# A change to a kernel

A Trainium2 kernel in raw Bass. Each change is traced through the code before it is run; then its result is given, and at the end why.

## The inputs

From the reference program:

~~~python
D_MODEL = 1024
BATCH = 1
SEQ = 256
DEPTH = 2
HEAD_DIM = 64
BRANCH_WIDTH = D_MODEL
N_BRANCH = 3
SSM_INNER = BRANCH_WIDTH
SSM_HEAD_DIM = 64
SSM_HEADS = SSM_INNER // SSM_HEAD_DIM
SSM_GROUPS = 4
SSM_HEADS_PER_GROUP = SSM_HEADS // SSM_GROUPS
SSM_STATE = 128
SSM_CONV_DIM = SSM_INNER + 2 * SSM_GROUPS * SSM_STATE
CONV_WIDTH = 4
SSD_CHUNK = 128
SWA_HEADS = BRANCH_WIDTH // HEAD_DIM
SWA_KV_HEADS = 4
SWA_GROUP = SWA_HEADS // SWA_KV_HEADS
SWA_WINDOW = 128
SWA_BLOCK = 128
FOX_HEADS = BRANCH_WIDTH // HEAD_DIM
FOX_BLOCK = 128
ROPE_THETA = 10000.0
NORM_EPS = 1e-6
IN_SIZES = (SSM_CONV_DIM, SSM_INNER, SSM_HEADS,
            SWA_HEADS * HEAD_DIM, SWA_KV_HEADS * HEAD_DIM, SWA_KV_HEADS * HEAD_DIM, BRANCH_WIDTH,
            FOX_HEADS * HEAD_DIM, FOX_HEADS * HEAD_DIM, FOX_HEADS * HEAD_DIM, FOX_HEADS, BRANCH_WIDTH,
            N_BRANCH * D_MODEL)
N_IN = sum(IN_SIZES)
DEPTH_2 = 1
MEM_LEN = 256
SSM_WIDTH = 512
SSM_GROUP = 16
SSM_STATE_2 = 64
def setup_inputs(seed=0):
    out = dict(first_inputs(seed))
    for name, value in second_inputs(seed + 1).items():
        if name != "x":
            out[name + "_2"] = value
    return out
def setup_inputs(seed=0):
    import zlib
    import numpy as np
    out = dict(_drawn_inputs(seed))
    spreads = {}
    factors = {'sinks': 3.731,
     'g_mem_2': 8.0,
     'lam_re_2': 64.0,
     'log_dt_2': 173.504,
     'c_im_2': 28.816,
     'g_q_2': 26.126,
     'g_k_2': 35.378,
     'g_qm_2': 6.594,
     'g_km_2': 7.961,
     'b_group_2': 52.976,
     'b_expert_2': 36.951,
     'lam_im_2': 8.0,
     'b_re_2': 8.0,
     'b_im_2': 8.0,
     'c_re_2': 8.0,
     'w_glu_2': 4.385,
     'g_ffn_2': 6.909}
    for name, (base, spread) in spreads.items():
        noise = np.random.default_rng([zlib.crc32(name.encode()), seed]).standard_normal(out[name].shape)
        drawn = base * np.exp(spread * noise) if base else spread * noise
        out[name] = __import__('jax').numpy.asarray(drawn.astype(out[name].dtype))
    for name, factor in factors.items():
        out[name] = (out[name] * factor).astype(out[name].dtype)
    return out
~~~

## The kernel

This version passes the check below. Parts that the changes do not touch are left out, as marked.

~~~python
from contextlib import ExitStack
from dataclasses import dataclass
import numpy as np
import concourse.bass as bass
from concourse import mybir
F32 = mybir.dt.float32
F32R = mybir.dt.float32r
BF16 = mybir.dt.bfloat16
I32 = mybir.dt.int32
ALU = mybir.AluOpType
ACT = mybir.ActivationFunctionType
AX = mybir.AxisListType.X
ADD, SUB, MUL, MAX, MIN = ALU.add, ALU.subtract, ALU.mult, ALU.max, ALU.min
P = 128
D = 1024
S = 256
T = S // P
KD = D // P
TURNS = 0.15915494309189535
ROUND = 12582912.0
PI, HALF_PI = 3.1415925, 1.5707963267948966
TWO_PI = (6.28125, 0.0019350051879882812, 3.019916050561733e-07)
LATER, STRUCK = 1e37, -1e38
LAYERS = 2
AHEAD = 3
PK = 2
CH = 512
EPS = 1e-6
NEG = -1e30
XBC, ZA, DT, KV, ZB = 0, 2048, 3072, 4112, 4624
QB, CQ, CK, CV, CF, CZ, GATES = 3088, 5648, 6672, 7696, 8720, 8736, 9760
N_IN = GATES + 3 * D
HEADS, HD = 16, 64
KVH = 4
GROUPS, RPG = 4, 4
CONV_W = 4
U2, Q2, KVI2, QM2, GATES2 = 0, 512, 1024, 1476, 1988
N_IN2 = GATES2 + 3 * D
SG, SH, SN = 32, 16, 64
ST = SG * SN // P
TOPK = min(256, S // 4)
EXP, FF = 32, 512
NGRP, EPG = 4, 8
MORE = 3
BLOCKS = EXP + MORE
PAIRS = (BLOCKS + 1) // 2
UNITS_OF = 12
# ... lines 48 to 55 stand in the diff
MEMORY = [1, 1, 1] + [1] * 6 + [1]
SSM = [1] + [1, 2] * 4 + [1, 1]
UNITS = [(t, h) for t in range(T) for q in range(0, HEADS, 4) for h in (q, q + 1)]
UNITS_DSA = [(t, h) for t in range(T) for q in range(0, 8, 4) for h in (q, q + 1)]
UNITS_MEM = [(t, h) for t in range(T) for h in range(0, 4, 2)]
def weave(main, side, n_main, shares):
    total, due, given = sum(shares), 0, 1
    next(main)
    for share in shares:
        next(side)
        due += share
        while given < n_main and given * total < due * n_main:
            next(main)
            given += 1
    for _ in main:
        pass
def run(steps):
    for _ in steps:
        pass
def chain(*parts):
    for p in parts:
        yield from p
def bc(ap, n):
    return ap.unsqueeze(2).to_broadcast([ap.shape[0], ap.shape[1], n])
class Awaited:
    def __init__(self):
        self.n = {}
    def __call__(self, sem, by=1):
        self.n[sem.name] = self.n.get(sem.name, 0) + by
        return self.n[sem.name]
class Own:
    def __init__(self, engine, sem):
        self.engine, self.sem, self.n = engine, sem, {}
        self.last = None
    def did(self, inst, sem=None, value=None):
        sem = self.sem if sem is None else sem
        if value is None:
            value = self.n.get(sem.name, 0) + 1
        self.n[sem.name] = value
        inst.then_inc(sem, 1)
        self.last = (sem, value)
    def prev(self):
        sem, value = self.last
        self.engine.wait_ge(sem, value)
class Banks:
    def __init__(self, slots):
        self.slots, self.at = slots, 0
    def turn(self):
        self.at += 1
        return self.slots[(self.at - 1) % len(self.slots)]
@dataclass
class Split:
    tag: tuple
    src: object
    pair: tuple
    n_k: int
    ready: object = None
    heads: object = None
    col0: object = None
    order: int = 0
@dataclass
class Chunk:
    name: tuple
    lhs: tuple
    src: object
    n_k: int
    n: int
    out: str
    dst: object = None
    scale: object = None
    bias: object = None
    first: bool = False
    split: object = None
    needs: object = None
    memory: bool = False
def build(nc, d, out):
    ctx = ExitStack()
    with ctx:
# ... lines 134 to 153 left out
        var_made, abs_made, max_made, sink_sum, conv_made, ya_made, soft_in, angle_made, rad_in, gelu_in, scaled_made = (
            sem(n) for n in ("var_made", "abs_made", "max_made", "sink_sum", "conv_made", "ya_made", "soft_in", "angle_made", "rad_in", "gelu_in", "scaled_made"))
# ... lines 156 to 176 left out
        small = sb("small", 1792)
# ... lines 178 to 205 left out
        dtr, fr_, dt, adt, z_a, q_a, lf, z_f, q_f = (tok(stat(32)) for _ in range(9))
# ... lines 207 to 222 left out
        dt_bias, a_log, d_skip, sinks, f_bias = (rows[:, 16 * i:16 * i + 16] for i in range(5))
# ... lines 224 to 274 left out
        for l in range(LAYERS):
# ... lines 276 to 282 left out
            e["window"] = (cols_of(("cf", l), w, CF, 16, fr_, 0) + cols_of(("cq", l), w, CQ, D, cq, 0, scale=HD ** -0.5)
# ... lines 284 to 368 left out
        def tensor_program(e):
# ... lines 370 to 379 left out
            def await_drained(key):
                b, n = acc[key]
                e.wait_ge(drained[b], n)
# ... lines 383 to 750 left out
            for l in range(LAYERS):
# ... lines 752 to 754 left out
                weave(dense(L[l]["mamba"]), mamba(l), n_pieces(L[l]["mamba"]), MAMBA)
                weave(dense(L[l]["window"]), window(l), n_pieces(L[l]["window"]), WINDOW)
# ... lines 757 to 783 left out
        def vector_program(v):
# ... lines 785 to 791 left out
            def await_drained(key):
                b, n = acc[key]
                v.wait_ge(drained[b], n)
            def tt(out_, a, b, op, sem=None, value=None):
                o.did(v.tensor_tensor(out_, a, b, op), sem, value)
            def ts(out_, a, s1, s2, op0, op1=None, sem=None, value=None):
                o.did(v.tensor_scalar(out_, a, s1, s2, op0) if op1 is None else v.tensor_scalar(out_, a, s1, s2, op0, op1), sem, value)
            def stt(out_, a, s1, b, op0, op1, sem=None, value=None):
                o.did(v.scalar_tensor_tensor(out_, a, s1, b, op0, op1), sem, value)
# ... lines 801 to 821 left out
                for t in range(T):
                    ts(dst3[:, t, :], src3[:, t, :], r[:, t:t + 1], None, MUL, sem=normed_made)
            def do_split(s):
                groups = list(groups_of(s))
                w = width_of(s)
                if s.col0 is None:
                    for g, (hi, lo), k in groups:
                        b, n, bank = await_full(("split", s.tag, g))
                        v.wait_ge(half_made, nx(half_made))
                        tt(lo, by_k(bank[:, 0:w * P], w), hi.bitcast(F32), SUB, drained[b], n)
                    return
                for g in range(len(groups) + 1):
                    if g < len(groups):
                        k = groups[g][2]
                        b, n, bank = await_full(("split", s.tag, g))
                        if g >= 2:
                            v.wait_ge(split_made, 4 * s.order - 5 + g)
                        tt(by_k(scratch[2 + g % 2][:, 0:w * P], w), by_k(bank[:, 0:w * P], w), bc(small_cols[:, s.col0 + k:s.col0 + k + w], P), MUL, drained[b], n)
                    if g:
                        hi, lo = groups[g - 1][1]
                        v.wait_ge(half_made, nx(half_made))
                        tt(lo, by_k(scratch[2 + (g - 1) % 2][:, 0:w * P], w), hi.bitcast(F32), SUB, split_made)
            def evict(c):
                for t in range(T):
                    if c.out == "silu":
                        e_t = scratch[n_silu[0] % 2]
                        n_silu[0] += 1
                        v.wait_ge(tanh_made, nx(tanh_made))
                        ts(e_t[:, 0:c.n], e_t[:, 0:c.n], 0.5, 0.5, MUL, ADD)
                        o.prev()
                        b, n, bank = await_full((c.name, t))
                        tt(c.dst(t), bank[:, 0:c.n], e_t[:, 0:c.n], MUL, drained[b], n)
                    elif c.out == "gate":
                        await_drained((c.name, t))
                        ts(scratch[2 + t][:, :], scratch[2 + t][:, :], 0.5, 0.5, MUL, ADD)
                    elif c.out == "branch":
                        b, n, bank = await_full((c.name, t))
                        o.prev()
                        if c.first:
                            tt(c.dst(t), bank[:, :], scratch[2 + t][:, :], MUL, drained[b], n)
                        else:
                            tt(scratch[2 + t][:, :], bank[:, :], scratch[2 + t][:, :], MUL, drained[b], n)
                            o.prev()
                            tt(c.dst(t), c.dst(t), scratch[2 + t][:, :], ADD, merged_ready)
                    elif c.out == "residual":
                        b, n, bank = await_full((c.name, t))
                        tt(c.dst(t), c.dst(t), bank[:, :], ADD, drained[b], n)
            def dense(chunks):
                for c in chunks:
                    if c.memory:
                        v.wait_ge(half_made, nx(half_made))
                        tt(hT[1], memT, hT[0].bitcast(F32), SUB, mem_halves)
                    if c.split is not None:
                        do_split(c.split)
                    for k0 in range(0, c.n_k, PK):
                        if k0 + PK == c.n_k:
                            evict(c)
                        yield
            def log1p_exp_neg_abs(r, x, z, q):
                stt(r, x, -1.0, x, MUL, MAX, abs_made)
                v.wait_ge(exp_abs, nx(exp_abs))
                ts(z, r, 2.0, None, ADD)
                o.prev()
                o.did(v.reciprocal(z, z))
                o.prev()
                tt(r, r, z, MUL)
                o.prev()
                tt(z, r, r, MUL)
                o.prev()
                ts(q, z, 1.0 / 17, None, MUL)
                for n in (15, 13, 11, 9, 7, 5, 3):
                    o.prev()
                    stt(q, q, 1.0 / n, z, ADD, MUL)
                o.prev()
                stt(q, q, 1.0, r, ADD, MUL)
                o.prev()
                ts(r, q, 2.0, None, MUL)
                o.prev()
# ... lines 900 to 906 stand in the diff
                        for k in range(KD):
                            c = half * KD + k
                            u, y = raw_c[half][:, k, :], conv[half][:, k, :]
                            wcol = small_cols[:, col["conv"] + w * 16 + c:col["conv"] + w * 16 + c + 1]
                            if w == 3:
                                ts(y, u, wcol, small_cols[:, col["conv_b"] + c:col["conv_b"] + c + 1], MUL, ADD)
                            else:
                                sh = 3 - w
                                v.wait_ge(*tap[k])
# ... lines 916 to 921 stand in the diff
                    tt(R[half][:, :], R[half][:, :], R[3 + half][:, :], MUL, conv_ready)
                    yield
                yield
                v.wait_ge(in_rows, 16 * (l + 1))
                await_drained(((("dt", l), 0), 1))
                tt(dtr, dtr, dt_bias.unsqueeze(1).to_broadcast([P, T, 16]), ADD)
                o.prev()
                log1p_exp_neg_abs(dt, dtr, z_a, q_a)
                stt(dt, dtr, 0.0, dt, MAX, ADD)
                o.prev()
                v.wait_ge(a_made, l + 1)
                stt(adt, dt, -1.0, na.unsqueeze(1).to_broadcast([P, T, 16]), MUL, MUL, adt_ready)
                await_drained(("x_tok", l, 3))
                for t in range(T):
                    tt(xdt[:, t, :].rearrange("p (h c) -> p h c", h=HEADS), x_tok[:, t, :].rearrange("p (h c) -> p h c", h=HEADS), bc(dt[:, t, :], HD), MUL)
                yield
                await_drained(("decs", l))
                o.prev()
                tt(xds.rearrange("p (h c) -> p h c", h=HEADS), xdt[:, 0, :].rearrange("p (h c) -> p h c", h=HEADS), bc(decs[:, 0:16], HD), MUL, xds_ready)
                yield
                yield
                for t in range(T):
                    b, n, bank = await_full(("cb", l, t))
                    tt(cb[:, t, :, :], bank[:, :].rearrange("p (g l) -> p g l", g=GROUPS), causal01.unsqueeze(1).to_broadcast([P, GROUPS, P]), MUL, drained[b], n)
                yield
                todo = [(t, g) for t in range(T) for g in range(GROUPS)]
                for i in range(len(todo) + 1):
                    if i < len(todo):
                        t, g = todo[i]
                        if i == 0:
                            await_full(("state", l, 2))
                        if i >= 2:
                            await_full(("seg", l, i - 2))
                        tt(seg[i % 2].rearrange("p (r k) -> p r k", r=RPG), above.unsqueeze(1).to_broadcast([P, RPG, P]),
                           bc(adt[:, t, g * RPG:(g + 1) * RPG], P), MUL, lhs_ready)
                        await_drained(("seg", l, i))
                        m3_ = dec[i % 2].rearrange("p (r l) -> p r l", r=RPG)
                        tt(m3_, m3_, cb[:, t, g, :].unsqueeze(1).to_broadcast([P, RPG, P]), MUL, m_ready)
                    if i >= 1:
                        t, g = todo[i - 1]
                        yg, xg = y_a[:, t, g * 256:(g + 1) * 256], x_tok[:, t, g * 256:(g + 1) * 256]
                        def by_r(a):
                            return a.rearrange("p (r c) -> p r c", r=RPG)
                        tt(by_r(yg), by_r(xg), bc(d_skip[:, g * RPG:(g + 1) * RPG], HD), MUL)
                        b, n, bank = await_full(("yd", l, i - 1))
                        o.prev()
                        if t == 0:
                            tt(yg, yg, bank[:, 0:256], ADD, drained[b], n)
                        else:
                            tt(yg, yg, bank[:, 0:256], ADD)
                            tt(by_r(xg), by_r(bank[:, 256:512]), bc(decs[:, 16 + g * RPG:16 + (g + 1) * RPG], HD), MUL, drained[b], n)
                            o.prev()
                            tt(yg, yg, xg, ADD)
                    yield
                o.prev()
                await_drained(((("za", l), 1), 1))
                tt(R[5][:, :], R[5][:, :], R[2][:, :], MUL, ya_made)
                v.wait_ge(ya_squared, l + 1)
                o.did(v.tensor_reduce(ss8, R[3][:, :].rearrange("p (g c) -> p g c", g=8), AX, ADD))
                o.prev()
                rsqrt(r8, ss8, 1.0 / 256, tmp8)
                y8 = R[5][:, :].rearrange("p (g c) -> p g c", g=8)
                tt(y8, y8, bc(r8, 256), MUL, y_a_ready)
                yield
            def rope(dst, src, cos, sin, heads, tmp, half=HD // 2):
                def b(a):
                    return a.unsqueeze(1).to_broadcast([P, heads, half])
                x1, x2 = src[:, :, 0:half], src[:, :, half:2 * half]
                t1, t2 = tmp[:, :, 0:half], tmp[:, :, half:2 * half]
                d1, d2 = dst[:, :, 0:half], dst[:, :, half:2 * half]
                tt(t1, x2, b(sin), MUL)
                tt(t2, x1, b(sin), MUL)
                tt(d1, x1, b(cos), MUL)
                tt(d2, x2, b(cos), MUL)
                o.prev()
                tt(d1, d1, t1, SUB)
                tt(d2, d2, t2, ADD)
                o.prev()
            def attention(tag, units, heads, dv, hs, keys_of, before, y3, stats_of, sink=None, gated=False):
                mx_all, sum_all = stats_of
                per_bank = min(CH // dv, heads)
                filled = {}
                for i in range(len(units) + 2):
                    if i < len(units):
                        t, h0 = units[i]
                        before(i, t, h0)
                        b, n, bank = await_full(("sc", tag, i))
                        c = t * heads + h0
                        mx = mx_all[:, c:c + hs + 1:hs]
                        o.did(v.tensor_reduce(mx, bank[:, 0:2 * keys_of(t)].rearrange("p (h k) -> p h k", h=2), AX, MAX))
                        o.prev()
                        if sink is not None:
                            tt(mx, mx, sink[:, h0:h0 + hs + 1:hs], MAX)
                            o.prev()
                        ts(mx, mx, -1.0, None, MUL, sem=max_made)
                    if i >= 2:
                        t, h0 = units[i - 2]
                        for j in range(2):
                            g = (t, (h0 + j * hs) // per_bank)
                            filled[g] = filled.get(g, 0) + 1
                            if filled[g] == per_bank:
                                first = g[1] * per_bank
                                finish(tag, g, t, first, i - 2, heads, dv, per_bank, y3, mx_all, sum_all, sink, gated)
                    yield
            def finish(tag, g, t, h0, unit, heads, dv, nh, y3, mx_all, sum_all, sink, gated):
                c = t * heads + h0
# ... lines 1028 to 1033 stand in the diff
                    o.prev()
                else:
                    await_drained(("sc", tag, unit))
                o.did(v.reciprocal(sm, sm))
                o.prev()
                dst = y3[:, t, h0 * dv:(h0 + nh) * dv]
                d3 = dst.rearrange("p (h c) -> p h c", h=nh)
                if gated:
                    tt(d3, d3, bc(sm, dv), MUL)
                    o.prev()
                    b, n, bank = await_full(("pv", tag) + g)
                    tt(dst, dst, bank[:, 0:nh * dv], MUL, drained[b], n)
                else:
                    b, n, bank = await_full(("pv", tag) + g)
                    tt(d3, bank[:, 0:nh * dv].rearrange("p (h c) -> p h c", h=nh), bc(sm, dv), MUL, drained[b], n)
            def window(l):
                await_drained(((("kv", l), 0), 1))
                for t in range(T):
                    rope(q_rot[:, t, :].rearrange("p (h c) -> p h c", h=HEADS), qb[:, t, :].rearrange("p (h c) -> p h c", h=HEADS),
                         cosT[:, t, :], sinT[:, t, :], HEADS, R[10][:, 0:D].rearrange("p (h c) -> p h c", h=HEADS))
                    rope(k_dup[:, t, :, 0, :], kvb[:, t, 0:256].rearrange("p (g c) -> p g c", g=KVH), cosT[:, t, :], sinT[:, t, :],
# ... lines 1055 to 1060 stand in the diff
                yield from attention(("b", l), UNITS, HEADS, HD, 2, lambda t: (t + 1) * P, lambda i, t, h0: None, y_b, att["b"], sink=sinks, gated=True)
                yield
# ... lines 1063 to 1074 stand in the diff
                        bm = lf_mats[(2 * i + j) % 4]
                        if t == 0:
                            ts(bm[:, 0:P], above, lf[:, 0, h:h + 1], None, MUL, sem=bias_mat)
                        else:
                            ts(bm[:, 0:P], above, lf[:, 0, h:h + 1], None, MUL)
                            ts(bm[:, P:3 * P], ones_gt, lf[:, 1, h:h + 1], None, MUL, sem=bias_mat)
                await_drained(((("zc", l), 1), 1))
                yield from attention(("c", l), UNITS, HEADS, HD, 2, lambda t: (t + 1) * P, mats, y_c, att["c"], gated=True)
                yield
            def sin_cos(x, n, tmp):
                ts(n, x, TURNS, ROUND, MUL, ADD)
                o.prev()
                ts(n, n, ROUND, None, SUB)
                for part in TWO_PI:
                    o.prev()
                    stt(x, n, -part, x, MUL, ADD)
                o.prev()
                ts(x, x, PI, -PI, MIN, MAX, angle_made)
                o.prev()
                stt(tmp, x, -1.0, x, MUL, MAX)
                o.prev()
                ts(tmp, tmp, -1.0, HALF_PI, MUL, ADD, angle_made)
            def prepare():
                v.wait_ge(in_pos, 32)
                o.did(v.tensor_copy(pos_f[:, :], R[10][:, 0:T + S].bitcast(I32)))
                o.prev()
                for t in range(T):
                    ts(ang[:, 32 * t:32 * t + 32], consts[:, 1024:1056], pos_f[:, t:t + 1], None, MUL)
                o.prev()
                sin_cos(ang, n2, tmp2)
                yield
                v.wait_ge(in_mem, 32)
                normalize(mem3, normed)
                for g in range(4):
                    b, n, bank = await_full(("memT", g))
                    t, k = divmod(4 * g, KD)
                    tt(memT[:, k:k + 4, t * P:(t + 1) * P], by_k(bank[:, :], 4), bc(small_cols[:, COLS2["g_mem"] + k:COLS2["g_mem"] + k + 4], P), MUL, drained[b], n)
                yield
                lre, lim = (small_cols[:, COLS2[n]:COLS2[n] + ST] for n in ("lam_re", "lam_im"))
                v.wait_ge(dt5_made, 1)
                tt(rad, lre, dt5, MUL, rad_in)
                tt(th, lim, dt5, MUL)
                o.prev()
                sin_cos(th, thn, tht)
                v.wait_ge(trig_made, 2)
                v.wait_ge(rad_made, 1)
                tt(nr, rad, c5, MUL)
                o.prev()
                ts(nr, nr, -1.0, None, ADD)
                tt(ni, rad, s5, MUL)
                tt(den, lre, lre, MUL)
                tt(tht, lim, lim, MUL)
                o.prev()
                tt(den, den, tht, ADD)
                o.prev()
                o.did(v.reciprocal(den, den))
                for dst, a1, a2, op in ((fr5, nr, ni, ADD), (fi5, ni, nr, SUB)):
                    tt(dst, a1, lre, MUL)
                    tt(tht, a2, lim, MUL)
                    o.prev()
                    tt(dst, dst, tht, op)
                    o.prev()
                    tt(dst, dst, den, MUL)
                o.prev()
                for j in range(7):
                    tt(wc[j + 1], wc[j], wc[j], MUL)
                    tt(tht, ws[j], ws[j], MUL)
                    o.prev()
                    tt(wc[j + 1], wc[j + 1], tht, SUB)
                    stt(ws[j + 1], wc[j], 2.0, ws[j], MUL, MUL)
                    o.prev()
                yield
                for half in range(2):
                    ec, es = by_k(R[half][:, :], 8), by_k(R[2 + half][:, :], 8)
                    tm = by_k(R[6][:, 0:D], 8)
                    o.did(v.memset(ec[:, :, 0:1], 1.0))
                    o.did(v.memset(es[:, :, 0:1], 0.0))
                    o.prev()
                    for j in range(8):
# ... lines 1154 to 1156 left out
                        for y, x1, x2, y1, y2, op in ((o_c, a_c, c_, a_s, s_, SUB), (o_s, a_c, s_, a_s, c_, ADD)):
# ... lines 1158 to 1164 left out
            def head_norm(x4, heads, c, gain, junk, st):
# ... lines 1166 to 1173 left out
                tt(x4, x4, gain.unsqueeze(1).to_broadcast([P, heads, c]), MUL)
# ... lines 1175 to 1233 left out
            def memory():
# ... lines 1235 to 1238 left out
                for t in range(T):
                    jv = by_h(R[8][:, 0:CH], 4)
                    for i, (x4, gain) in enumerate(((by_h(qm3[:, t, :], 4), g_qm), (by_h(kmv[:, t, 0:CH], 4), g_km))):
# ... lines 1242 to 1249 left out
                        tt(x4, x4, gain.unsqueeze(1).to_broadcast([P, 4, 128]), MUL, heads_ready)
# ... lines 1251 to 1255 left out
            def ssm():
# ... lines 1257 to 1262 left out
                def turned(k, j2):
# ... lines 1264 to 1278 left out
                    tt(vim[:, sl, :], vim[:, sl, :], tmp[:, sl, :], SUB)
                    o.prev()
                def grow(k):
                    ec, es = angle(k)
                    vre, vim = (by_k(a, 4) for a in v_at[k % 2])
                    for x, g in ((vre, gre), (vim, gim)):
                        for i in range(4):
                            o.did(v.tensor_tensor_scan(g[:, i, :], rad[:, 4 * k + i:4 * k + i + 1].to_broadcast([P, S]), x[:, i, :], 0.0, MUL, ADD))
# ... lines 1287 to 1290 left out
                    tt(vre, vre, tmp, SUB)
# ... lines 1292 to 1297 left out
                for k in range(5):
                    if k < 4:
                        turned(k, 0)
                    if k:
                        b, n, bank = await_full(("ys", k - 1))
                        dcol = small_cols[:, COLS2["d_skip"] + k - 1:COLS2["d_skip"] + k]
                        stt(ysT[:, k - 1, :], uT[:, k - 1, :], dcol, bank[:, 0:S], MUL, ADD, drained[b], n)
# ... lines 1305 to 1327 left out
            def softmax(x, red, m):
# ... lines 1329 to 1331 left out
                tt(x3_, x3_, bc(red, m), SUB, soft_in)
# ... lines 1333 to 1339 left out
            def first_of_highest(x, m, top, hot, key):
                order = consts[:, 1056:1056 + m].unsqueeze(1).to_broadcast([P, T, m])
# ... lines 1342 to 1351 left out
            def router_low():
                v.wait_ge(half_made, nx(half_made))
                tt(r_lo, R[1][:, 0:KD * (NGRP + EXP)].rearrange("p (k n) -> p k n", k=KD), r_hi.bitcast(F32), SUB, router_ready)
            def low_half(u):
                v.wait_ge(m_hi, u + 1)
                hi, lo = unit_halves(u)
                tt(lo, unit_raw(u), hi.bitcast(F32), SUB, m_lo)
            def route():
# ... lines 1360 to 1362 left out
                tt(lg3, lv[:, :, 0:NGRP], b_grp.unsqueeze(1).to_broadcast([P, T, NGRP]), ADD)
                tt(le3, lv[:, :, NGRP:NGRP + EXP], b_exp.unsqueeze(1).to_broadcast([P, T, EXP]), ADD, drained[b], n)
# ... lines 1365 to 1379 left out
                stt(ep, hot1, -2.0, ep, MUL, ADD)
                o.prev()
                first_of_highest(ep3, EPG, top2, h2, key_2)
                def over_groups(dst, mask):
                    for t in range(T):
                        tt(dst[:, t * EXP:(t + 1) * EXP].rearrange("p (g b) -> p g b", g=NGRP), mask[:, t, :].unsqueeze(1).to_broadcast([P, NGRP, EPG]),
# ... lines 1386 to 1393 left out
                for t in range(T):
                    stt(value[:, t, 0:EXP], c3[:, t, :], token_row[:, t:t + 1], s3[:, t, :], MUL, ADD)
# ... lines 1396 to 1399 left out
            def route_more():
                ts(over, count, 128.0, None, ALU.is_gt)
                o.prev()
                o.did(v.tensor_tensor_scan(rank, unit_row[:, 0:1].to_broadcast([P, EXP]), over, 0.0, MUL, ADD))
# ... lines 1404 to 1406 left out
                tt(more_hot, rank.unsqueeze(1).to_broadcast([P, MORE, EXP]), bc(unit_row[:, 0:MORE], EXP), ALU.is_equal)
                o.prev()
                wide = scratch[2][:, 0:2 * T * MORE * EXP].rearrange("p (q j e) -> p q j e", q=2 * T, j=MORE)
                tt(wide, both[:, :, 0:EXP].unsqueeze(2).to_broadcast([P, 2 * T, MORE, EXP]), more_hot.unsqueeze(1).to_broadcast([P, 2 * T, MORE, EXP]), MUL)
                narrow = scratch[3][:, 0:MORE * EXP].rearrange("p (j e) -> p j e", j=MORE)
                tt(narrow, more_hot, index_row.unsqueeze(1).to_broadcast([P, MORE, EXP]), MUL)
# ... lines 1413 to 1417 left out
                for t in range(T):
                    ts(place[:, t, EXP:BLOCKS], place[:, t, EXP:BLOCKS], 128.0, None, SUB)
            def slots_of(q):
                for t in range(T):
                    tt(slots[q % 2][:, t, :, :], unit_row.unsqueeze(1).to_broadcast([P, 2, P]), bc(place[:, t, 2 * q:2 * q + 2], P), ALU.is_equal,
# ... lines 1423 to 1432 left out
            def rows_to_store(q):
# ... lines 1434 to 1436 left out
                stt(row_i[:, 2 * q:2 * q + 2], bank[:, 0:2], -1.0, row_f, ADD, ADD, drained[b], n)
# ... lines 1438 to 1442 left out
            def moe():
# ... lines 1444 to 1453 left out
                for x in range(BLOCKS + 1):
                    for i in range(units_in(x)):
# ... lines 1456 to 1465 left out
                        if x and i == (3 if x < BLOCKS else 0):
# ... lines 1467 to 1469 left out
                            tt(lo[:, :], bank[:, :], hi[:, :].bitcast(F32), SUB, drained[b], n)
# ... lines 1471 to 1487 left out
                for t in range(T):
                    v.wait_ge(in_y[t], 16)
                    yt = R[2 + t][:, :].rearrange("p (c d) -> p c d", c=2)
                    stt(x3[:, t, :], yt[:, 0, :], top1[:, t:t + 1], x3[:, t, :], MUL, ADD)
                    o.prev()
                    stt(x3[:, t, :], yt[:, 1, :], top2[:, t:t + 1], x3[:, t, :], MUL, ADD, x_final)
# ... lines 1494 to 1497 left out
            for l in range(LAYERS):
# ... lines 1499 to 1501 left out
                weave(dense(L[l]["mamba"]), mamba(l), n_pieces(L[l]["mamba"]), MAMBA)
                weave(dense(L[l]["window"]), window(l), n_pieces(L[l]["window"]), WINDOW)
# ... lines 1504 to 1510 left out
            for t in range(T):
                stt(x3[:, t, :], x3[:, t, :], r[:, t:t + 1], R[9][:, 0:D], MUL, MUL, scaled_made)
# ... lines 1513 to 1520 left out
            tt(yT[1][:, 0:4, :], ysT, yT[0][:, 0:4, :].bitcast(F32), SUB, ys_halves)
# ... lines 1522 to 1525 left out
            for t in range(T):
                stt(normed3[:, t, :], x3[:, t, :], r[:, t:t + 1], gain_row, MUL, MUL, normed_made)
# ... lines 1528 to 1530 left out
        def scalar_program(a):
# ... lines 1532 to 1540 left out
            def await_drained(key):
                b, n = acc[key]
                a.wait_ge(drained[b], n)
# ... lines 1544 to 1620 left out
                a.copy(dst, bank).then_inc(drained[b], 1)
            def copy_blocks(key, yT_, n_k):
                w = min(4, n_k)
                for g in range(T * n_k // w):
                    t, k = divmod(g * w, n_k)
                    b, bank = await_full(key + (g,))
                    a.copy(yT_[:, k:k + w, t * P:(t + 1) * P], by_k(bank[:, 0:w * P], w)).then_inc(drained[b], 1)
            def exp_of_abs(r):
                a.wait_ge(abs_made, nx(abs_made))
                a.activation(r, r, ACT.Exp, scale=-1.0).then_inc(exp_abs, 1)
            def mamba(l):
                for half in range(2):
                    copy_blocks(("raw", l, half), raw_c[half], KD)
                    yield
                    a.wait_ge(conv_made, nx(conv_made))
                    a.activation(R[3 + half][:, :], R[half][:, :], ACT.Tanh, scale=0.5).then_inc(tanh_made, 1)
                    yield
                for g in range(4):
                    t, k = divmod(4 * g, KD)
                    b, bank = await_full(("x_tok", l, g))
                    a.copy(x_tok[:, t, k * P:(k + 4) * P], bank[:, :]).then_inc(drained[b], 1)
                b, bank = await_full(("b_tok", l, 0))
                a.copy(b_tok, bank[:, :].rearrange("p (g n) -> p g n", g=GROUPS)).then_inc(drained[b], 1)
                yield
                a.wait_ge(in_rows, 16 * (l + 1))
                exp_of_abs(dt)
                a.activation(na, a_log, ACT.Exp).then_inc(a_made, 1)
                yield
                b, bank = await_full(("decs", l))
                a.activation(decs, bank[:, 0:32], ACT.Exp).then_inc(drained[b], 1)
                yield
                for g in range(0, GROUPS, 2):
                    b, bank = await_full(("state", l, g))
                    a.copy(state[:, g * 256:(g + 2) * 256], bank[:, :]).then_inc(drained[b], 1)
                yield
                yield
                for n in range(9):
                    if n < 8:
                        if n >= 2:
                            await_full(("yd", l, n - 2))
                        b, bank = await_full(("seg", l, n))
                        a.activation(dec[n % 2], bank[:, :], ACT.Exp).then_inc(drained[b], 1)
                    yield
                a.wait_ge(ya_made, l + 1)
                a.activation(R[3][:, :], R[5][:, :], ACT.Square).then_inc(ya_squared, 1)
                rsqrt(r8, ss8)
                yield
            def attention(tag, units, heads, dv, hs, keys_of, p_buf, pT_buf, stats_of, sink=False):
                mx_all, sum_all = stats_of
                per_bank = min(CH // dv, heads)
                filled = {}
                for i in range(len(units) + 2):
                    if i < len(units):
                        t, h0 = units[i]
                        keys, c = keys_of(t), t * heads + h0
                        a.wait_ge(max_made, nx(max_made))
                        b, bank = await_full(("sc", tag, i))
                        for j in range(2):
                            done = a.activation(p_buf[i % 2][:, j * keys:(j + 1) * keys], bank[:, j * keys:(j + 1) * keys], ACT.Exp,
                                                bias=mx_all[:, c + j * hs:c + j * hs + 1], accum_out=sum_all[:, c + j * hs:c + j * hs + 1])
                        done.then_inc(drained[b], 1)
                    if 1 <= i <= len(units):
                        n = 2 * keys_of(units[i - 1][0])
                        b, bank = await_full(("pt", tag, i - 1))
                        a.copy(pT_buf[(i - 1) % 2][:, 0:n], bank[:, 0:n]).then_inc(drained[b], 1)
                    if i >= 2 and sink:
                        t, h0 = units[i - 2]
                        for j in range(2):
                            g = (t, (h0 + j * hs) // per_bank)
                            filled[g] = filled.get(g, 0) + 1
                            if filled[g] == per_bank:
                                c = t * heads + g[1] * per_bank
                                a.wait_ge(sink_sum, nx(sink_sum))
                                a.activation(es_b[:, c:c + per_bank], es_b[:, c:c + per_bank], ACT.Exp).then_inc(sink_exp, 1)
                    yield
            p_4, pT_4 = [R[4][:, 0:CH], R[4][:, CH:2 * CH]], [R[4][:, 2 * CH:3 * CH], R[4][:, 3 * CH:4 * CH]]
            p_9, pT_9 = [R[9][:, 0:CH], R[9][:, CH:2 * CH]], [R[9][:, 2 * CH:3 * CH], R[9][:, 3 * CH:4 * CH]]
            def window(l):
# ... lines 1699 to 1704 stand in the diff
                yield from attention(("b", l), UNITS, HEADS, HD, 2, lambda t: (t + 1) * P, p_4, pT_4, att["b"], sink=True)
                yield
            def forget(l):
                copy_blocks(("qTc", l), qT, KD)
# ... lines 1709 to 1715 stand in the diff
                a.wait_ge(angle_made, nx(angle_made))
                a.activation(sn, x, ACT.Sin)
                a.wait_ge(angle_made, nx(angle_made))
                a.activation(cs, tmp, ACT.Sin).then_inc(trig_made, 1)
            def prepare():
                sin_cos(sn2, cs2, ang, tmp2)
                yield
                a.wait_ge(in_mem, 32)
                rms_factor(mem3, normed)
                yield
                ldt = small_cols[:, COLS2["log_dt"]:COLS2["log_dt"] + ST]
                a.activation(dt5, ldt, ACT.Exp).then_inc(dt5_made, 1)
                a.wait_ge(rad_in, 1)
                a.activation(rad, rad, ACT.Exp).then_inc(rad_made, 1)
                sin_cos(s5, c5, th, tht)
                yield
                yield from idle(len(PREPARE) - 3)
            def sparse():
                for t in range(T):
                    rsqrt(hn[2 * t][1][:, 0:8], hn[2 * t][0][:, 0:8])
                    rsqrt(hn[2 * t + 1][1][:, 0:1], hn[2 * t + 1][0][:, 0:1])
                    yield
                copy_blocks(("aT",), aT, KD)
                yield
                yield
                yield
                yield from attention("dsa", UNITS_DSA, 8, HD, 2, lambda t: S, p_9, pT_9, att["dsa"])
                yield
            def memory():
                for t in range(T):
                    for i in range(2):
                        ss, r, tmp = (x[:, 0:4] for x in hn[4 + 2 * t + i])
                        rsqrt(r, ss)
                    yield
                copy_blocks(("qTm",), qT_m, 4)
                copy_blocks(("kTm",), kT_m, 4)
                yield
                yield from attention("mem", UNITS_MEM, 4, 128, 1, lambda t: S, p_9, pT_9, att["mem"])
                yield
            def ssm():
                copy_blocks(("uT",), uT, 4)
                yield
                yield from idle(8)
                yield
                g1 = R[8][:, 0:D]
                a.wait_ge(gelu_in, 1)
                a.activation(g1, g1, ACT.Tanh, scale=0.5 * 2.0 * (2.0 / np.pi) ** 0.5).then_inc(gelu_tanh, 1)
                for k in (0, 2):
                    b, bank = await_full(("glu", k))
                    a.activation(g1[:, k * S:(k + 2) * S], bank[:, :], ACT.Tanh, scale=0.5).then_inc(drained[b], 1)
                yield
            def softmax(x):
                a.wait_ge(soft_in, nx(soft_in))
                a.activation(x, x, ACT.Exp).then_inc(exp_soft, 1)
            def fill(q, f):
                b, bank = await_full(("xt", q, f))
                a.copy(xt[q % 2][0][:, f:f + 2, :], by_k(bank[:, :], 2)).then_inc(drained[b], 1)
            def high_half(u):
                a.wait_ge(in_moe[(u // 2) % 6], 16 * (u // 12 + 1))
                if u >= RING:
                    a.wait_ge(m_used, u - RING + 1)
                elif u < 4:
                    a.wait_ge(*used_at[max(n for n in range(len(pieces)) if n % 4 == u)])
                elif u < 6:
                    await_full((("out2", 1), 1))
                else:
                    await_full(("router",))
                a.copy(unit_halves(u)[0], unit_raw(u)).then_inc(m_hi, 1)
            def moe():
                for t in range(T):
                    a.wait_ge(normed_made, n_normed + t + 1)
                    a.copy(ht[0][:, t, :], normed3[:, t, :]).then_inc(ht_hi_made, 1)
                for u in range(LOOK):
                    high_half(u)
                softmax(lg)
                softmax(le)
                for f in range(0, 8, 2):
# ... lines 1793 to 1826 left out
            for l in range(LAYERS):
# ... lines 1828 to 1832 left out
                weave(dense(L[l]["mamba"]), mamba(l), n_pieces(L[l]["mamba"]), MAMBA)
                weave(dense(L[l]["window"]), window(l), n_pieces(L[l]["window"]), WINDOW)
# ... lines 1835 to 1860 left out
        def pool_program(g):
            o = Own(g, own_pool)
            n_piece, n_fed = [0], [0]
            def feed(upto):
                while n_fed[0] <= min(upto, len(pieces) - 1):
# ... lines 1866 to 1869 left out
                    g.tensor_tensor(lo, raw_of(n), hi.bitcast(F32), SUB).then_inc(w_lo, 1)
# ... lines 1871 to 1876 left out
            def scale_quarter(k):
# ... lines 1878 to 1888 left out
                g.tensor_tensor(c0, c0, tmc[:, 1, :, :], SUB)
# ... lines 1890 to 1910 left out
            def moe():
                for t in range(T):
                    g.wait_ge(ht_hi_made, t + 1)
                    g.tensor_tensor(ht[1][:, t, :], normed3[:, t, :], ht[0][:, t, :].bitcast(F32), SUB).then_inc(ht_lo_made, 1)
# ... lines 1915 to 1925 left out
        def sync_program(s):
# ... lines 1927 to 1946 left out
            def load_rows(l):
# ... lines 1948 to 1951 left out
                s.dma_start(rows[:, 0:80], d["rows"][:, r0:r0 + 80].to_broadcast([P, 80])).then_inc(in_rows, 16)
            def prepare():
# ... lines 1954 to 1959 left out
                s.dma_start(pos_i[:, T:T + S], d["pos"].to_broadcast([P, S])).then_inc(in_pos, 16)
# ... lines 1961 to 1997 left out
            s.dma_start(rows2[:, :], d["rows"][:, r0:r0 + n_small].to_broadcast([P, n_small])).then_inc(in_rows2, 16)
            b, n = acc[("memT", 3)]
            s.wait_ge(full[b], n)
            s.dma_start(R[9][:, 0:D], d["rows"][:, ROWS2["final"]:ROWS2["final"] + D].to_broadcast([P, D])).then_inc(in_final, 16)
# ... lines 2002 to 2009 left out
            s.dma_start(gain_row, d["rows"][:, ROWS2["ffn"]:ROWS2["ffn"] + D].to_broadcast([P, D])).then_inc(in_gain, 16)
# ... lines 2011 to 2060 left out
def kernel(**inputs):
# ... lines 2062 to 2084 left out
    for l in range(LAYERS):
        rat.append(addr(a["dt_bias"][l]))
        for n in ("a_log", "d_skip", "sinks", "f_bias", "gate_bias"):
# ... lines 2088 to 2122 left out
~~~

## The check

Each version is built for the chip and then run in the instruction-level simulator with its race detector on. The run must end, and the outputs must be finite and agree with the reference within bounds. A version can fail by a data race, a semaphore race, a deadlock, NaN or inf, wrong values, a read of memory that it has not written, or a refusal by the build. The simulator fills memory that was never written with NaN and refuses most reads of bytes that still belong to an earlier tile.

## Change 1, to the kernel above

~~~diff
--- before.py
+++ after.py
@@ -48,8 +48,8 @@
 N_UNITS = UNITS_OF * BLOCKS
 RING, LOOK = 8, 6
 SKIP = 1048576.0
-MAMBA = [1, 8, 1, 8, 1, 3, 1, 1, 1] + [1] * 9 + [1]
-WINDOW = [1, 1, 1, 1] + [1] * 18 + [1]
+MAMBA = [7, 2, 7, 3, 1, 3, 1, 1, 1] + [1] * 9 + [1]
+WINDOW = [4, 4, 1, 1] + [1] * 18 + [1]
 FORGET = [1, 1] + [1] * 18 + [1]
 PREPARE = [1, 4, 3] + [1, 1, 1, 1, 1, 1, 2, 2] * 2 + [1]
 SPARSE = [1, 1, 1, 1, 1] + [1] * 10 + [1]
@@ -900,7 +900,6 @@
             def mamba(l):
                 col = COLS1[l]
                 for half in range(2):
-                    yield
                     await_drained(("raw", l, half, 3))
                     for w in (3, 0, 1, 2):
                         made = []
@@ -916,6 +915,7 @@
                                 stt(y[:, sh:S], u[:, 0:S - sh], wcol, y[:, sh:S], MUL, ADD, conv_made if (w, k) == (2, KD - 1) else None)
                             made.append(o.last)
                         tap = made
+                    yield
                     v.wait_ge(tanh_made, nx(tanh_made))
                     ts(R[3 + half][:, :], R[3 + half][:, :], 0.5, 0.5, MUL, ADD)
                     o.prev()
@@ -1028,6 +1028,7 @@
                 sm, mx = sum_all[:, c:c + nh], mx_all[:, c:c + nh]
                 if sink is not None:
                     es = es_b[:, c:c + nh]
+                    o.prev()
                     tt(es, sink[:, h0:h0 + nh], mx, ADD, sink_sum)
                     v.wait_ge(sink_exp, nx(sink_exp))
                     tt(sm, sm, es, ADD)
@@ -1055,6 +1056,11 @@
                          KVH, R[10][:, 0:256].rearrange("p (h c) -> p h c", h=KVH))
                     o.did(v.tensor_copy(k_dup[:, t, :, 1, :], k_dup[:, t, :, 0, :]), rope_ready)
                     yield
+                await_drained(((("cf", l), 0), 1))
+                tt(fr_, fr_, f_bias.unsqueeze(1).to_broadcast([P, T, 16]), ADD)
+                o.prev()
+                log1p_exp_neg_abs(lf, fr_, z_f, q_f)
+                stt(lf, fr_, 0.0, lf, MIN, SUB)
                 yield
                 yield
                 await_drained(((("zb", l), 1), 1))
@@ -1063,12 +1069,6 @@
             def forget(l):
                 yield
                 yield
-                await_drained(((("cf", l), 0), 1))
-                tt(fr_, fr_, f_bias.unsqueeze(1).to_broadcast([P, T, 16]), ADD)
-                o.prev()
-                log1p_exp_neg_abs(lf, fr_, z_f, q_f)
-                stt(lf, fr_, 0.0, lf, MIN, SUB)
-                o.prev()
                 def mats(i, t, h0):
                     for j in range(2):
                         h = h0 + 2 * j
@@ -1699,6 +1699,7 @@
                 yield
                 yield
                 copy_blocks(("qT", l), qT, KD)
+                exp_of_abs(lf)
                 yield
                 copy_blocks(("kT", l), kT_b, KVH)
                 yield
@@ -1709,7 +1710,6 @@
                 yield
                 copy_blocks(("kTc", l), kT_c, KD)
                 yield
-                exp_of_abs(lf)
                 yield from attention(("c", l), UNITS, HEADS, HD, 2, lambda t: (t + 1) * P, p_4, pT_4, att["c"])
                 yield
             def sin_cos(sn, cs, x, tmp):
~~~

### Trace

1. The hunks, in order:
   - Shares: `MAMBA` goes from total 35 to 36, `WINDOW` from 23 to 29. The lengths stay 19 and 23.
   - Vector `mamba`: in each half the `yield` moves from before the convolution to before the `tanh_made` wait.
   - `finish`: an `o.prev()` is added before `tt(es, ...)`.
   - Vector `window`: the `cf`/`fr_`/`lf` block is added in its third step. Vector `forget`: the block is removed, with the `o.prev()` after `stt(lf...)`.
   - Scalar: `exp_of_abs(lf)` moves from `forget` to after the `qT` copies in `window`.

2. Do the step counts still match? Vector `mamba` yields twice per half before and after. Vector `window` still yields after t=0, after t=1, then twice. Scalar `window` shows yield, yield, `qT`, `kT`, then attention. `weave` makes one `next(side)` per share, so no StopIteration arises from the printed generators.

3. Half 0 of the convolution now sits in vector step 1 and waits `await_drained(("raw", l, 0, 3))`. Scalar step 1 does `copy_blocks(("raw", l, half), ...)`, in the same step and after the same first dense piece. The dense work there is left out; were it about 32 pieces, the old first share would have needed 32/35, already met by the initial `next(main)`. On that count no dense piece lay between the old yield and the convolution, and one more would be a chunk's second piece, which evicts nothing on Vector, so half 0's order is unchanged. The tensor engine's `mamba` is left out, but scalar already blocked on these transposes in step 1.

4. `tanh_made` carries both silu tanhs and convolution tanhs. Could the counts cross? Scalar emits the convolution tanh in steps 2 and 4; vector now consumes it in steps 2 and 4. Both use the same shares and pieces, so a silu evicted before step 2 is counted before it on both sides. Half 1: scalar copies raw in step 3, vector convolves in step 3 and increments `conv_made`; scalar waits for it in step 4. The chain has no cycle.

5. Added `o.prev()` in `finish`: `last` is the `max_made` increment just issued while i < 16, or an earlier own or `drained[b]` increment in the two tail trips. Each was issued before the wait, so it cannot hang. It only adds order between the `mx` write and the `es` read.

6. The `cf` block: can scalar block on `abs_made` before it has drained `cf`? Vector waits for the drain of `(("cf", l), 0), 1` before it makes `abs_made`. `cf` is first in `e["window"]`; n_k = 8 at PK = 2 gives four pieces, the evict on the fourth. Printed `cf` and `cq` alone give 4 + 2·4 = 12 pieces. After two shares due = 8, and given stops at the first value with given·29 ≥ 96, which is 4. More pieces only raise it. So the evict is issued on every engine before step 3, whichever engine drains `cf`.

7. Is there a cycle in step 3? Scalar first copies `qT`, needing the transposes, which need `rope_ready` from vector steps 1 and 2. Vector then waits `exp_abs`. Nothing printed makes those transposes need vector's third step. The exchange order stays `dt` then `lf` on both engines, so `abs_made` and `exp_abs` counts agree.

8. Operands: `fr_`, `lf`, `z_f` and `q_f` are separate `tok(stat(32))` buffers. `f_bias` arrives in the row load already awaited in `mamba` by `v.wait_ge(in_rows, 16 * (l + 1))`. It is now read earlier than before, so a reload meets it no sooner.

9. The removed `o.prev()` after `stt(lf...)`: may `mats` read stale `lf`? The Trainium skill warns that a same-engine read after write needs a semaphore despite DRAIN. Between them stands the whole window attention, where `o.did(v.tensor_reduce(...))` is followed by `o.prev()` on the own semaphore, at a count beyond the `lf` write's. That closes the hazard. Layer 1's overwrite of `lf` follows layer 0's `mats` on the same queue, with many such waits between.

10. New shares also move dense evictions earlier: `cq` can now be written before scalar's `qT` copies. The allocation of `cq` and the use of each chunk's `needs` are left out; no printed line shows an alias with `qb` or `q_rot`.

11. No fault follows from the printed lines. The riskiest access is the early read of `fr_` with its scalar exchange; the four pieces issued under the new `WINDOW` close it. The remaining doubt is hidden aliasing under the new pacing. The forecast is a pass.

Verdict before the run: it passes the check (chance of passing: 77 in 100).

### Result

The version passed the check. It also gave the right result on a Trainium2 chip.

## Why change 1 passed

A near version failed with a data race:

~~~text
RaceCondition: Single-core race (core 0)
READ(small) without proper synchronization with prior op WRITE(small) which is DVE instruction #291, but this READ is only synchronized with DVE instructions through #290.
Prior Instruction I-11936 : DVE TensorScalarPtr wait:S[dve]>=208 out=[dt.float32@small_set+399:[[1792, 128], [2, 2]]] in=[dt.float32@small_set+399:[[1792, 128], [2, 2]], -1] op0=AluOpType.mult reverse0=False op1=AluOpType.bypass reverse1=False apply_transpose=False is_tensor_scalar_addr=False is_scalar_tensor_tensor=False is_tensor_tensor_scan=False negate_second_output=False  update:S[max_made]++1
[cut]
~~~

From that version to this one:

~~~diff
--- before.py
+++ after.py
@@ -1029,4 +1029,5 @@
                 if sink is not None:
                     es = es_b[:, c:c + nh]
+                    o.prev()
                     tt(es, sink[:, h0:h0 + nh], mx, ADD, sink_sum)
                     v.wait_ge(sink_exp, nx(sink_exp))
~~~

The place most easily broken is `finish` with a sink, in the last trip of window attention. `UNITS` has 16 entries and `per_bank` is 8, so the sink `finish` runs at i = 5, 9, 13 and 17. In the first three, the newest unit it reads (i-2) is covered: unit i-1's `tensor_reduce` and its `o.prev()` came later on the same engine. At i = 17 it reads unit 15's maxima, negated by `ts(mx, mx, -1.0, None, MUL, sem=max_made)` at i = 15. Attention issues no further Vector instruction between, and `v.wait_ge(sink_exp, ...)` follows the read.

The added `o.prev()` waits for that `ts`, or for a later eviction. Without it, the near version's message names a `READ(small)` against DVE #291, a two-element multiply with `S[max_made]++1`, synchronized only through #290. The message as cut does not print the reader, but the one line that differs is a wait directly before `tt(es, sink[:, h0:h0 + nh], mx, ADD, sink_sum)`, which reads `mx`, and only i = 17 leaves that read uncovered.

The message shows the missing order, and the Trainium skill's VectorE page warns of it: a Vector read of what the same engine has just written is not safe by program order; it needs a wait or an explicit drain. The earlier passing kernel lacked this wait; a dense eviction's own wait between the two trips likely covered it under the old `WINDOW` pacing, though the piece counts are left out. The near version on a chip: not run.

The trace in hindsight. Step 5 decided it, by noting order "between the `mx` write and the `es` read", but it did not find that this order was needed.

Step 5 is false in "an earlier own or `drained[b]` increment in the two tail trips": only i = 17 calls `finish`, and `last` there is unit 15's `max_made` increment, which the step leaves out for the tail, unless a later dense eviction replaced it. Step 11 is false in "The riskiest access is the early read of `fr_`": the near version's race was on `mx` in `small`.

Step 3's "about 32 pieces" is a guess, since `e["mamba"]` is left out. Steps 7 and 10 also rest on left-out lines; the result settles their doubts about a cycle and about aliasing for this version. The totals 35, 36, 23 and 29 and the four pieces recount correctly.

To carry over. When interleaving shares change, check the tail trips of a software-pipelined loop: a Vector read of its own earlier write needs a wait or an explicit drain there that does not depend on other work happening to fall between.
